# A change to a kernel

A Trainium2 kernel in Tile. Each change is traced through the code before it is run; then its result is given, and at the end why.

## The inputs

From the reference program:

~~~python
D_MODEL = 2048
BATCH = 1
SEQ = 256
DEPTH = 2
MEM_LEN = 256
CHUNK = 64
CONV_K = 4
NORM_EPS = 1e-6
L2_EPS = 1e-6
N_EVEN = (DEPTH + 1) // 2
N_ODD = DEPTH // 2
A_HEADS = 8
A_DK = 128
A_DV = D_MODEL // 2 // A_HEADS
A_QK = A_HEADS * A_DK
A_V = A_HEADS * A_DV
B_HEADS = 8
B_DK = 128
B_DV = D_MODEL // 2 // B_HEADS
B_QK = B_HEADS * B_DK
B_V = B_HEADS * B_DV
HY_SIZES = (A_QK, A_QK, A_V, A_V, B_QK, B_QK, B_V, B_V, B_HEADS, B_HEADS)
HY_PROJ = sum(HY_SIZES)
HY_MIX = A_V + B_V
SSD_DINNER = 2 * D_MODEL
SSD_HEADDIM = 64
SSD_HEADS = SSD_DINNER // SSD_HEADDIM
SSD_GROUPS = 8
SSD_DSTATE = 128
SSD_CONV_DIM = SSD_DINNER + 2 * SSD_GROUPS * SSD_DSTATE
SSD_PROJ = SSD_DINNER + SSD_CONV_DIM + SSD_HEADS
XA_HEADS = 4
XA_HEAD_DIM = 128
XA_DIM = XA_HEADS * XA_HEAD_DIM
D_FF = ((8 * D_MODEL + 3 * 256 - 1) // (3 * 256)) * 256
kernel_name = 'hybrid_hgrn2_gdn_ssd_trunk'
_drawn_inputs = setup_inputs
def setup_inputs(seed: int = 0) -> dict:
    key = jax.random.key(seed)
    ks = jax.random.split(key, 32)
    return {
        'x': _normal(ks[0], (BATCH, SEQ, D_MODEL), 1.0),
        'mem': _normal(ks[1], (BATCH, MEM_LEN, D_MODEL), 1.0),
        'norm_mix': _gain(ks[2], (DEPTH, D_MODEL)),
        'norm_xattn': _gain(ks[3], (DEPTH, D_MODEL)),
        'norm_mem': _gain(ks[4], (DEPTH, D_MODEL)),
        'norm_ffn': _gain(ks[5], (DEPTH, D_MODEL)),
        'norm_final': _gain(ks[6], (D_MODEL,)),
        'hy_w_in': _dense(ks[7], (N_EVEN, D_MODEL, HY_PROJ)),
        'hgrn_lb_logits': _normal(ks[8], (N_EVEN + 1, A_QK), 0.1),
        'hgrn_norm': _gain(ks[9], (N_EVEN, A_V)),
        'gdn_conv_w': _normal(ks[10], (N_EVEN, CONV_K, B_QK + B_QK + B_V), CONV_K ** -0.5),
        'gdn_a_log': _a_log(ks[11], (N_EVEN, B_HEADS)),
        'gdn_dt_bias': _dt_bias(ks[12], (N_EVEN, B_HEADS)),
        'gdn_norm': _gain(ks[13], (N_EVEN, B_V)),
        'hy_w_out': _dense(ks[14], (N_EVEN, HY_MIX, D_MODEL)),
        'ssd_w_in': _dense(ks[15], (N_ODD, D_MODEL, SSD_PROJ)),
        'ssd_conv_w': _normal(ks[16], (N_ODD, CONV_K, SSD_CONV_DIM), CONV_K ** -0.5),
        'ssd_conv_b': _normal(ks[17], (N_ODD, SSD_CONV_DIM), 0.02),
        'ssd_dt_bias': _dt_bias(ks[18], (N_ODD, SSD_HEADS)),
        'ssd_a_log': _a_log(ks[19], (N_ODD, SSD_HEADS)),
        'ssd_d': 1.0 + _normal(ks[20], (N_ODD, SSD_HEADS), 0.1),
        'ssd_norm': _gain(ks[21], (N_ODD, SSD_DINNER)),
        'ssd_w_out': _dense(ks[22], (N_ODD, SSD_DINNER, D_MODEL)),
        'xa_wq': _dense(ks[23], (DEPTH, D_MODEL, XA_DIM)),
        'xa_wk': _dense(ks[24], (DEPTH, D_MODEL, XA_DIM)),
        'xa_wv': _dense(ks[25], (DEPTH, D_MODEL, XA_DIM)),
        'xa_wo': _dense(ks[26], (DEPTH, XA_DIM, D_MODEL)),
        'ffn_w_gate': _dense(ks[27], (DEPTH, D_MODEL, D_FF)),
        'ffn_w_up': _dense(ks[28], (DEPTH, D_MODEL, D_FF)),
        'ffn_w_down': _dense(ks[29], (DEPTH, D_FF, D_MODEL)),
    }
def setup_inputs(seed=0):
    import zlib
    import numpy as np
    out = dict(_drawn_inputs(seed))
    spreads = {}
    factors = {'norm_xattn': 8.0,
     'norm_mem': 8.0,
     'norm_ffn': 2.794,
     'norm_final': 2.785,
     'hgrn_lb_logits': 8.0,
     'hgrn_norm': 5.421,
     'gdn_norm': 5.556,
     'ssd_conv_b': 3.218,
     'ssd_norm': 4.342}
    for name, (base, spread) in spreads.items():
        noise = np.random.default_rng([zlib.crc32(name.encode()), seed]).standard_normal(out[name].shape)
        drawn = base * np.exp(spread * noise) if base else spread * noise
        out[name] = jnp.asarray(drawn.astype(out[name].dtype))
    for name, factor in factors.items():
        out[name] = (out[name] * factor).astype(out[name].dtype)
    return out
~~~

## The kernel

This version passes the check below.

~~~python
from contextlib import ExitStack
import numpy as np
import concourse.bass as bass
import concourse.tile as tile
from concourse import mybir
from concourse._compat import with_exitstack
F32 = mybir.dt.float32
F32R = mybir.dt.float32r
U32 = mybir.dt.uint32
I32 = mybir.dt.int32
AF = mybir.ActivationFunctionType
ALU = mybir.AluOpType
AX = mybir.AxisListType
PSUM = bass.MemoryType.PSUM
P = 128
D = 2048
T = 256
KT = D // P
DFF = 5632
EPS = 1e-6
COLS = {}
_n = 0
for _name, _w in (("norm_mix", 32), ("norm_xattn", 32), ("norm_mem", 32), ("norm_ffn", 32), ("norm_final", 16),
                  ("lb", 16), ("hgrn_norm", 8), ("gdn_conv", 96), ("gdn_norm", 8),
                  ("ssd_conv", 192), ("ssd_conv_b", 48), ("ssd_norm", 32), ("ssd_d", 32),
                  ("gdn_a_log", 1), ("gdn_dt_bias", 1), ("ssd_a_log", 1), ("ssd_dt_bias", 1)):
    COLS[_name] = (_n, _w)
    _n += _w
NCOLS = _n
C_ID, C_GT, C_LE = 0, 128, 256
C_LV = 384
LEVELS = (1, 2, 4, 8, 16, 32, 64)
XT4 = [(0, 4, n, 512) for n in range(0, D, 512)]
BLOCKS = {
    "hy_w_in": [(0, KT, n, 512) for n in range(0, 8192, 512)] + [(0, KT, 8080, P)],
    "hy_w_out": [(k, 8, n, 512) for k in (0, 8) for n in range(0, D, 512)],
    "ssd_w_in": ([(0, KT, n, 512) for n in range(0, 8192, 512)] + [(0, KT, n, 256) for n in range(8192, 10240, 256)]
                 + [(0, KT, 10176, P)]),
    "ssd_w_out": [(k, KT, n, 512) for k in (0, KT) for n in range(0, D, 512)],
    "xa_wq": [(0, KT, 0, 512)], "xa_wk": [(0, KT, 0, 512)],
    "xa_wv": [(0, KT, 0, 256), (0, KT, 256, 256)],
    "xa_wo": XT4,
    "ffn_w_gate": [(0, KT, n, 512) for n in range(0, DFF, 512)],
    "ffn_w_up": [(0, KT, n, 512) for n in range(0, DFF, 512)],
    "ffn_w_down": ([(k, nk, n, 512) for k, nk in ((0, 16), (16, 16), (32, 12)) for n in range(0, 1536, 512)]
                   + [(0, 16, 1536, 512), (16, 16, 1536, 512)]
                   + [(32, 12, n, 256) for n in (1536, 1792)]),
}
FIRST = {}
for _name, _blocks in BLOCKS.items():
    _t = 0
    for _k, _nk, _c, _w in _blocks:
        FIRST[_name, _k, _c, _w] = _t
        _t += _nk * _w // 1024
BUFS = {"b2": 4, "tmp": 2, "sm": 2}
NCST = C_LV + 128 * len(LEVELS)
def constants():
    a = np.arange(P)[:, None]
    b = np.arange(P)[None, :]
    parts = [a == b, a > b, a <= b]
    for s in LEVELS:
        parts.append(((b // s) % 2 == 1) & (a // s == b // s - 1))
    return np.concatenate([p.astype(np.float32) for p in parts], axis=1)
@with_exitstack
def trunk(ctx: ExitStack, tc: tile.TileContext, A: dict, out: bass.AP, dbg=None, stop=None):
    nc = tc.nc
    pe, act, dve, pool = nc.tensor, nc.scalar, nc.vector, nc.gpsimd
    cp = ctx.enter_context(tc.tile_pool(name="const", bufs=1))
    wp = ctx.enter_context(tc.tile_pool(name="w", bufs=4))
    up = ctx.enter_context(tc.tile_pool(name="u", bufs=16))
    mp = ctx.enter_context(tc.tile_pool(name="m", bufs=1))
    dp = ctx.enter_context(tc.tile_pool(name="d", bufs=1, space=bass.MemoryType.DRAM))
    pa = ctx.enter_context(tc.tile_pool(name="pa", bufs=4, space=PSUM))
    pm = ctx.enter_context(tc.tile_pool(name="pm", bufs=4, space=PSUM))
    cols = cp.tile([P, NCOLS], F32, name="cols")
    nc.scalar.dma_start(cols[:, 0:KT], A["cols"][:, 0:KT])
    warm = cp.tile([P, 1], F32, name="warm")
    pool.memset(warm, 1.0)
    act.activation(warm, warm, AF.Square)
    cst = cp.tile([P, C_LV], F32, name="cst")
    ident = cst[:, C_ID:C_ID + P]
    le = cst[:, C_LE:C_LE + P]
    eps = cp.tile([P, 1], F32, name="eps")
    pool.memset(eps, EPS)
    mr = cp.tile([P, 2, P], F32R, name="mr")
    gt_r, ones_r = mr[:, 0, :], mr[:, 1, :]
    gt, ones = gt_r.bitcast(F32), ones_r.bitcast(F32)
    def constants_in():
        nc.sync.dma_start(cst, A["cst"][:, 0:C_LV])
        nc.sync.dma_start(cols[:, KT:], A["cols"][:, KT:])
        dve.tensor_copy(gt_r, cst[:, C_GT:C_GT + P])
        dve.tensor_scalar(ones_r, ident, 0.0, 1.0, op0=ALU.mult, op1=ALU.add)
    def col(name, i=0, n=1):
        o = COLS[name][0] + i
        return cols[:, o:o + n]
    def mm(o, lhsT, rhs, start=True, stop=True):
        pe.matmul(o, lhsT=lhsT, rhs=rhs, start=start, stop=stop, skip_group_check=True)
    def tt(e, o, a, b, op):
        e.tensor_tensor(o, a, b, op=op)
    def stt(o, a, s, b, op0, op1):
        dve.scalar_tensor_tensor(o, a, s, b, op0=op0, op1=op1)
    def t4(tag, shape, dt=F32):
        return mp.tile(shape, dt, name=tag, tag=tag, bufs=BUFS.get(tag, 1))
    def psb(shape=None):
        return pm.tile(shape or [P, 512], F32, name="mx", tag="mx")
    def log_exp_tables():
        tc.keep_in_program_order(act.preload_act_table_set("natural_log_exp_and_others"))
    def rsqrt(o, x, n, eps=EPS):
        shape = list(o.shape)
        tag = "b2" if shape[-1] > 8 else "sm"
        v, w = t4(tag, shape), t4(tag, shape)
        if isinstance(eps, float):
            dve.tensor_scalar(v, x, 1.0 / n, eps, op0=ALU.mult, op1=ALU.add)
        else:
            stt(v, x, 1.0 / n, eps, ALU.mult, ALU.add)
        dve.tensor_scalar(o.bitcast(I32), v.bitcast(I32), -0.5, float(0x5F3759DF), op0=ALU.mult, op1=ALU.add)
        for _ in range(3):
            tt(dve, w, o, o, ALU.mult)
            stt(w, w, -0.5, v, ALU.mult, ALU.mult)
            stt(o, w, 1.5, o, ALU.add, ALU.mult)
    def split(hi, lo, src):
        act.copy(hi, src)
        tt(dve, lo, src, hi.bitcast(F32), ALU.subtract)
    def wtiles(W, k0, nk, n0, n):
        step = 1024 // n
        name, layer = W
        t = FIRST[name, k0, n0, n]
        for kg in range(0, nk, step):
            raw = wp.tile([P, step, n], F32, name="wr", tag="wr", bufs=4)
            nc.sync.dma_start(raw, A[name][layer, t + kg // step].rearrange("p (k n) -> p k n", n=n))
            wh = wp.tile([P, step, n], F32R, name="wh", tag="wh")
            wl = wp.tile([P, step, n], F32R, name="wl", tag="wl")
            split(wh, wl, raw)
            for kk in range(step):
                yield kg + kk, wh[:, kk, :], wl[:, kk, :]
    def wstat(W, n0, n, u, k0=0, nk=KT):
        nt = n // P
        accs = [pa.tile([P, min(2, nt), T], F32, name="acc", tag="acc") for _ in range((nt + 1) // 2)]
        for k, wh, wl in wtiles(W, k0, nk, n0, n):
            xh, xl = u[k // 4][0][:, k % 4, :], u[k // 4][1][:, k % 4, :]
            for c in range(nt):
                o = accs[c // 2][:, c % 2, :]
                sl = slice(c * P, (c + 1) * P)
                mm(o, wh[:, sl], xh, k == 0 and c % 2 == 0, False)
                mm(o, wh[:, sl], xl, False, False)
                mm(o, wl[:, sl], xh, False, k == nk - 1)
        return accs
    def xstat(W, n0, n, u):
        accs = [pa.tile([P, n], F32, name="acc", tag="acc") for _ in range(2)]
        for k, wh, wl in wtiles(W, 0, KT, n0, n):
            for a in range(2):
                xh = u[k // 4][0][:, k % 4, a * P:(a + 1) * P]
                xl = u[k // 4][1][:, k % 4, a * P:(a + 1) * P]
                mm(accs[a], xh, wh, k == 0, False)
                mm(accs[a], xh, wl, False, False)
                mm(accs[a], xl, wh, False, k == KT - 1)
        return accs
    def utiles():
        return (up.tile([P, 4, T], F32R, name="u", tag="u"), up.tile([P, 4, T], F32R, name="u", tag="u"))
    class Lazy(list):
        def __init__(self, make):
            super().__init__()
            self.make = make
        def __getitem__(self, i):
            while len(self) <= i:
                self.make(len(self))
            return super().__getitem__(i)
    class SquareSum:
        def __init__(self):
            self.s = cp.tile([P, T], F32, name="ss", tag="ss", bufs=2)
            self.first = True
        def add(self, src):
            for i in range(2):
                q = t4("b2", [P, 2, T])
                act.activation(q, src[:, 2 * i:2 * i + 2], AF.Square)
                if self.first:
                    tt(pool, self.s, q[:, 0], q[:, 1], ALU.add)
                    self.first = False
                else:
                    tt(pool, q[:, 0], q[:, 0], q[:, 1], ALU.add)
                    tt(pool, self.s, self.s, q[:, 0], ALU.add)
        def rows(self, n, last=None):
            rB = cp.tile([P, T], F32, name="rB", tag="rB", bufs=2)
            ps = psb([P, T])
            mm(ps, ones, self.s, True, last is None)
            if last is not None:
                mm(ps, ones, last, False, True)
            if last is None:
                rsqrt(rB, ps, n)
            else:
                act.activation(rB, ps, AF.Ln, bias=eps, scale=1.0 / n)
                act.activation(rB, rB, AF.Exp, scale=-0.5)
            return rB
    class Norm:
        def __init__(self, gain, load=None, hi=act):
            self.hi = hi
            self.gain = gain
            self.u = Lazy(lambda nb: self.block(nb, load(nb))) if load else []
            self.ss = SquareSum()
            self.rB = self.r = None
        def block(self, nb, src):
            hi, lo = utiles()
            for c in range(4):
                g = col(self.gain[0], self.gain[1] + nb * 4 + c)
                if self.hi is act:
                    act.activation(hi[:, c], src[:, c], AF.Copy, scale=g)
                else:
                    dve.tensor_scalar(hi[:, c], src[:, c], g, None, op0=ALU.mult)
                stt(lo[:, c], src[:, c], g, hi[:, c].bitcast(F32), ALU.mult, ALU.subtract)
            self.u.append((hi, lo))
            self.ss.add(src)
            return hi, lo
        def column(self):
            if self.r is not None:
                return self.r
            self.r = cp.tile([P, 2], F32, name="r", tag="r", bufs=2)
            ps = psb([P, 2])
            for a in range(2):
                mm(ps[:, a:a + 1], self.ss.s[:, a * P:(a + 1) * P], ones[:, 0:1])
            rsqrt(self.r, ps, D)
            return self.r
        def row(self):
            if self.rB is None:
                self.rB = self.ss.rows(D)
            return self.rB
        def scaled(self, o, acc, n=2):
            tt(dve, o, acc, self.row().unsqueeze(1).to_broadcast([P, n, T]), ALU.mult)
    h = [cp.tile([P, 4, T], F32, name=f"h{nb}") for nb in range(4)]
    def blk(W, nb):
        return W[nb * 512:(nb + 1) * 512, :].rearrange("(k p) t -> p k t", p=P)
    def project(W, u, k0, nk, done=None, parts=None):
        for nb in range(4):
            n = 256 if nb == 3 and (W[0], k0, nb * 512, 512) not in FIRST else 512
            for c in range(0, 512, n):
                accs = wstat(W, nb * 512 + c, n, u, k0, nk)
                for i, acc in enumerate(accs):
                    j = c // 256 + i
                    hb = h[nb][:, 2 * j:2 * j + 2]
                    tt(dve, hb, hb, acc, ALU.add)
                    if parts:
                        parts(nb, j, hb)
            if done:
                done(nb)
    def softplus(o, x, shape):
        e = t4("b2", shape)
        w = t4("b2", shape)
        c = t4("b2", shape)
        act.activation(e, x, AF.Abs)
        act.activation(e, e, AF.Exp, scale=-1.0)
        dve.tensor_scalar(w, e, 1.0, None, op0=ALU.add)
        dve.tensor_scalar(c, w, -1.0, None, op0=ALU.add)
        tt(dve, c, e, c, ALU.subtract)
        act.activation(w, w, AF.Ln)
        act.activation(e, w, AF.Exp, scale=-1.0)
        tt(dve, c, c, e, ALU.mult)
        tt(dve, c, c, w, ALU.add)
        stt(o, x, 0.0, c, ALU.max, ALU.add)
    def conv(c, raw, m, w):
        act.activation(c, raw[:, m, 3:3 + T], AF.Copy, scale=w[:, 3:4])
        for i in range(3):
            stt(c, raw[:, m, i:i + T], w[:, i:i + 1], c, ALU.mult, ALU.add)
    def padded(n=4):
        raw = t4("raw", [P, 4, T + 3])
        pool.memset(raw[:, 0:n, 0:3], 0.0)
        return raw
    def decays(gs, h0, pool_e):
        gs, cj = gs
        E = t4(pool_e, [P, 4, 3, P])
        gle = []
        for a in range(2):
            g2 = t4("tmp", [P, 2, 4, P], F32R)
            for q in range(2):
                tt(pool, g2[:, q], gs[q][:, a, h0:h0 + 4].bitcast(F32).unsqueeze(2).to_broadcast([P, 4, P]),
                   le.unsqueeze(1).to_broadcast([P, 4, P]), ALU.mult)
            gle.append(g2)
        p00, p01, p11 = psb([P, 4, P]), psb([P, 4, P]), psb([P, 4, P])
        mm(p00, gt_r, gle[0][:, 0], True, False)
        mm(p00, gt_r, gle[0][:, 1], False, True)
        act.activation(E[:, :, 0, :], p00, AF.Exp)
        mm(p01, ones_r, gle[1][:, 0], True, False)
        mm(p01, ones_r, gle[1][:, 1], False, True)
        for m in range(4):
            act.activation(E[:, m, 1, :], p01[:, m], AF.Exp, bias=cj[:, h0 + m:h0 + m + 1])
        mm(p11, gt_r, gle[1][:, 0], True, False)
        mm(p11, gt_r, gle[1][:, 1], False, True)
        act.activation(E[:, :, 2, :], p11, AF.Exp)
        return E
    def decay_parts(gT, n):
        gh, gl = t4("gh", [P, 2, n], F32R), t4("gl", [P, 2, n], F32R)
        split(gh, gl, gT)
        cj = t4("cj", [P, n])
        ps = psb([P, n])
        mm(ps, gt, gT[:, 0, :])
        dve.tensor_copy(cj, ps)
        return (gh, gl), cj
    def head_norm(o_ps, gate, yT, eps):
        ms = cp.tile([P, 2, 4], F32, name="hms", tag="hms", bufs=2)
        for a in range(2):
            sq = t4("b2", [P, 4, P])
            act.activation(sq, o_ps[a], AF.Square)
            dve.tensor_reduce(ms[:, a], sq, axis=AX.X, op=ALU.add)
        rsqrt(ms, ms, P, eps)
        for a in range(2):
            y = t4("b2", [P, 4, P])
            for m in range(4):
                stt(y[:, m], o_ps[a][:, m], ms[:, a, m:m + 1], gate[:, a, m * P:(m + 1) * P], ALU.mult, ALU.mult)
            for m in range(4):
                pe.transpose(yT[m // 2][:, m % 2, a * P:(a + 1) * P], y[:, m], ident)
    def head_out(yT, norm, g):
        hi, lo = utiles()
        for m in range(4):
            w = col(norm, g * 4 + m)
            ps = yT[m // 2][:, m % 2, :]
            act.activation(hi[:, m, :], ps, AF.Copy, scale=w)
            stt(lo[:, m, :], ps, w, hi[:, m, :].bitcast(F32), ALU.mult, ALU.subtract)
        return hi, lo
    def gate_rows(N, W, n0, func=AF.Silu, tag="gate", n=512):
        o = t4(tag, [P, 2, 512])
        for c in range(0, 512, n):
            accs = xstat(W, n0 + c, n, N.u)
            r = N.column()
            for a in range(2):
                act.activation(o[:, a, c:c + n], accs[a], func, scale=r[:, a:a + 1])
                if func == AF.Sigmoid:
                    stt(o[:, a, c:c + n], accs[a], r[:, a:a + 1], o[:, a, c:c + n], ALU.mult, ALU.mult)
        return o
    def hybrid(N, nxt):
        W = ("hy_w_in", 0)
        lv = t4("big", [P, len(LEVELS) + 1, P])
        mask64 = lv[:, len(LEVELS), :].rearrange("p (a b) -> p a b", a=2)
        pool.memset(mask64, 1.0)
        pool.memset(mask64[:, :, 0:1], 0.0)
        def small_heads():
            acc = wstat(W, 8080, P, N.u)[0]
            small = t4("w", [P, T])
            sp = t4("gate", [P, T])
            na = cp.tile([P, 1], F32, name="na", tag="na", bufs=2)
            N.scaled(small.unsqueeze(1), acc, 1)
            dve.tensor_scalar(sp, small, col("gdn_dt_bias"), None, op0=ALU.add)
            act.activation(small, small, AF.Sigmoid)
            softplus(sp, sp, [P, T])
            act.activation(na, col("gdn_a_log"), AF.Exp)
            dve.tensor_scalar(sp, sp, na, -1.0, op0=ALU.mult, op1=ALU.mult)
            bt = t4("bt", [P, 2, 8])
            gT = t4("gT", [P, 2, 8])
            for a in range(2):
                ps = psb([P, 2, P])
                pe.transpose(ps[:, 0, :], small[:, a * P:(a + 1) * P], ident)
                pe.transpose(ps[:, 1, :], sp[:, a * P:(a + 1) * P], ident)
                dve.tensor_copy(bt[:, a, :], ps[:, 0, 112:120])
                dve.tensor_copy(gT[:, a, :], ps[:, 1, 120:128])
            return decay_parts(gT, 8), bt
        def conv_in(j, g, o):
            accs = wstat(W, 4096 + 1024 * j + 512 * g, 512, N.u)
            if (j, g) == (1, 0):
                constants_in()
            raw = padded()
            for i in range(2):
                N.scaled(raw[:, 2 * i:2 * i + 2, 3:3 + T], accs[i])
            for m in range(4):
                conv(o[:, m, :], raw, m, col("gdn_conv", 4 * (8 * j + 4 * g + m), 4))
        d_m, d_x, d_t = [dp.tile([8, P + 1, P], F32, name=f"scratch{i}", tag=f"scratch{i}") for i in range(3)]
        def square(d, a):
            return d[4 * a:4 * a + 4, 0:P, :].rearrange("m j i -> j m i")
        def blocks(d):
            v = d.rearrange("x r c -> x (r c)").rearrange("x (b q) -> x b q", b=8)[:, :, 0:16 * P]
            return v.rearrange("x b (r c) -> x b r c", c=P)[:, :, :, 0:16]
        def levels_in():
            nc.sync.dma_start(lv[:, 0:len(LEVELS)], A["cst"][:, C_LV:NCST].rearrange("p (l n) -> p l n", n=P))
            zero = t4("b2", [P, 4, P])
            pool.memset(zero, 0.0)
            for d in (d_x, d_t):
                for a in range(2):
                    nc.gpsimd.dma_start(square(d, a), zero)
        heads = []
        def gdn(g):
            kq = t4("kq", [P, 4, 2, T])
            nps = psb([P, 2, 2, 4])
            E = None
            for j, dst in ((1, 0), (0, 1)):
                c = kq[:, :, dst, :]
                conv_in(j, g, c)
                if not heads:
                    heads.extend(small_heads())
                if E is None:
                    E = decays(heads[0], 4 * g, "D")
                    for b in (0, 2):
                        tt(pool, E[:, :, b, :], E[:, :, b, :], le.unsqueeze(1).to_broadcast([P, 4, P]), ALU.mult)
                act.activation(c, c, AF.Silu)
                sq = t4("tmp", [P, 4, T])
                act.activation(sq, c, AF.Square)
                for a in range(2):
                    for m in range(4):
                        mm(nps[:, dst, a, m:m + 1], sq[:, m, a * P:(a + 1) * P], ones[:, 0:1])
            if g == 0:
                levels_in()
            nv, rk = t4("nv", [P, 2, 2, 4]), t4("rk", [P, 2, 4])
            dve.tensor_scalar(nv, nps, EPS, None, op0=ALU.add)
            rsqrt(rk, nps[:, 0], 1)
            tt(dve, nv[:, 0], nv[:, 0], rk, ALU.mult)
            tt(dve, rk, rk, rk, ALU.mult)
            tt(dve, rk, rk, heads[1][:, :, 4 * g:4 * g + 4], ALU.mult)
            dve.tensor_scalar(nv[:, 1], nv[:, 1], EPS * P, None, op0=ALU.mult)
            c = t4("cv", [P, 4, T])
            conv_in(2, g, c)
            act.activation(c, c, AF.Silu)
            v = t4("vt", [P, 2, 4, P])
            for a in range(2):
                ps = psb([P, 4, P])
                for m in range(4):
                    pe.transpose(ps[:, m], c[:, m, a * P:(a + 1) * P], ident)
                tt(dve, v[:, a], ps, nv[:, 0, a].unsqueeze(2).to_broadcast([P, 4, P]), ALU.mult)
            gate = gate_rows(N, W, 7168 + 512 * g)
            M = t4("MD", [P, 4, 3, P])
            for m in range(4):
                p0 = psb([P, 2, 2, P])
                mm(p0, kq[:, m, 0, 0:P], kq[:, m])
                p1 = psb([P, 2, P])
                mm(p1, kq[:, m, 0, P:T], kq[:, m, :, P:T])
                b0, b1 = rk[:, 0, m:m + 1], rk[:, 1, m:m + 1]
                stt(M[:, m, 0:2], p0[:, 0], b0, E[:, m, 0:2], ALU.mult, ALU.mult)
                stt(M[:, m, 2], p1[:, 0], b1, E[:, m, 2], ALU.mult, ALU.mult)
                stt(E[:, m, 0:2], p0[:, 1], b0, E[:, m, 0:2], ALU.mult, ALU.mult)
                stt(E[:, m, 2], p1[:, 1], b1, E[:, m, 2], ALU.mult, ALU.mult)
            for a in range(2):
                nc.gpsimd.dma_start(square(d_m, a), M[:, :, 2 * a, :])
            U = t4("b2", [64, 16, 16])
            nc.gpsimd.dma_start(U, blocks(d_m))
            x = t4("b2", [64, 2, 16, 16])
            w = t4("b2", [64, 16, 16])
            pool.memset(x, 0.0)
            pool.memset(x[:, 0].rearrange("p a b -> p (a b)")[:, ::17], 1.0)
            for k in range(15):
                n, r = 15 - k, k + 1
                o, e = x[:, 0, 0:r, r:16], w[:, 0:r, r:16]
                tt(dve, e, x[:, 0, 0:r, k:r].to_broadcast([64, r, n]),
                   U[:, k:r, r:16].to_broadcast([64, r, n]), ALU.mult)
                tt(dve, o, o, e, ALU.subtract)
            dve.tensor_copy(x[:, 1].rearrange("p a b -> p b a"), x[:, 0])
            X = t4("X", [P, 2, 4, P])
            XT = t4("XT", [P, 2, 4, P])
            for q, (d, t) in enumerate(((d_x, X), (d_t, XT))):
                nc.gpsimd.dma_start(blocks(d), x[:, q])
                for a in range(2):
                    nc.gpsimd.dma_start(t[:, a], square(d, a))
            for li, s in enumerate(LEVELS):
                if s < 16:
                    continue
                mb = lv[:, li, :].unsqueeze(1).to_broadcast([P, 4, P])
                for a in range(2):
                    B = t4("b2", [P, 4, P])
                    tt(pool, B, M[:, :, 2 * a, :], mb, ALU.mult)
                    ps = psb([P, 4, P])
                    for m in range(4):
                        mm(ps[:, m], B[:, m], XT[:, a, m])
                    R = t4("b2", [P, 4, P])
                    act.copy(R, ps)
                    pX = psb([P, 4, P])
                    for m in range(4):
                        mm(pX[:, m], R[:, m], X[:, a, m])
                    if s < 64:
                        pT = psb([P, 4, P])
                        for m in range(4):
                            mm(pT[:, m], X[:, a, m], R[:, m])
                    tt(dve, X[:, a], X[:, a], pX, ALU.subtract)
                    if s < 64:
                        tt(dve, XT[:, a], XT[:, a], pT, ALU.subtract)
            w = t4("w", [P, 2, 4, P])
            ps = psb([P, 4, P])
            for m in range(4):
                mm(ps[:, m], X[:, 0, m], v[:, 0, m])
            act.copy(w[:, 0], ps)
            ps = psb([P, 4, P])
            for m in range(4):
                mm(ps[:, m], M[:, m, 1], w[:, 0, m])
            tt(dve, v[:, 1], v[:, 1], ps, ALU.subtract)
            ps = psb([P, 4, P])
            for m in range(4):
                mm(ps[:, m], X[:, 1, m], v[:, 1, m])
            act.copy(w[:, 1], ps)
            return finish(g, w, gate, lambda m: E[:, m, 0], lambda m: E[:, m, 1], lambda m: E[:, m, 2], "gdn_norm", nv[:, 1])
        def finish(g, v, gate, S00, S01, S11, norm, eps):
            os = [psb([P, 4, P]) for _ in range(2)]
            for m in range(4):
                mm(os[0][:, m], S00(m), v[:, 0, m])
            for m in range(4):
                mm(os[1][:, m], S01(m), v[:, 0, m], True, False)
                mm(os[1][:, m], S11(m), v[:, 1, m], False, True)
            yT = [psb([P, 2, T]) for _ in range(2)]
            head_norm(os, gate, yT, eps)
            return head_out(yT, norm, g)
        def hgrn(g):
            kq = t4("kq", [P, 2, 4, T])
            lf = t4("tmp", [P, 4, T])
            accs = wstat(W, 1024 + 512 * g, 512, N.u)
            fs = t4("raw", [P, 4, T])
            for i in range(2):
                N.scaled(fs[:, 2 * i:2 * i + 2], accs[i])
            act.activation(lf, fs, AF.Sigmoid)
            act.activation(fs, fs, AF.Sigmoid, scale=-1.0)
            for m in range(4):
                dve.tensor_scalar(kq[:, 0, m], fs[:, m], lb[:, 1, 4 * g + m:4 * g + m + 1], None, op0=ALU.mult)
            accs = wstat(W, 512 * g, 512, N.u)
            fs = t4("raw", [P, 4, T])
            for i in range(2):
                N.scaled(fs[:, 2 * i:2 * i + 2], accs[i])
            act.activation(kq[:, 1], fs, AF.Sigmoid)
            tt(dve, kq[:, 1], kq[:, 1], fs, ALU.mult)
            gate = gate_rows(N, W, 3072 + 512 * g, AF.Sigmoid)
            G = t4("cv", [P, 4, T])
            for m in range(4):
                l0, l1 = lb[:, 0, 4 * g + m:4 * g + m + 1], lb[:, 1, 4 * g + m:4 * g + m + 1]
                act.activation(lf[:, m], lf[:, m], AF.Ln, bias=l0, scale=l1)
                for a in range(2):
                    sl = slice(a * P, (a + 1) * P)
                    dve.tensor_tensor_scan(G[:, m, sl], lv[:, len(LEVELS), :], lf[:, m, sl], 0.0,
                                           op0=ALU.mult, op1=ALU.add)
            k, q = kq[:, 0], kq[:, 1]
            S = t4("D", [P, 12, P])
            for i in range(2):
                ps = psb([P, 4, P])
                for x in range(4):
                    m, a = i * 2 + x // 2, x % 2
                    sl = slice(a * P, (a + 1) * P)
                    mm(ps[:, x], k[:, m, sl], q[:, m, sl])
                tt(dve, S[:, 4 * i:4 * i + 4], ps, ident.unsqueeze(1).to_broadcast([P, 4, P]), ALU.mult)
            for li, s in enumerate(LEVELS):
                nb = 1024 // (2 * s)
                vw = lambda t: t.rearrange("p h (b two s) -> p (h b) two s", two=2, s=s)
                Xl = t4("tmp", [P, 4, T])
                Xv, Gv = vw(Xl), vw(G)
                ref = Gv[:, :, 0, s - 1:s].to_broadcast([P, nb, s])
                tt(dve, Xv[:, :, 0, :], ref, Gv[:, :, 0, :], ALU.subtract)
                if s < 64:
                    tt(dve, Xv[:, :, 1, :], Gv[:, :, 1, :], ref, ALU.subtract)
                    act.activation(Xl, Xl, AF.Exp)
                else:
                    act.activation(Xv[:, :, 0, :], Xv[:, :, 0, :], AF.Exp)
                    act.activation(Xv[:, :, 1, :], Gv[:, :, 1, :], AF.Exp)
                tt(pool, Xv[:, :, 0, :], Xv[:, :, 0, :], vw(k)[:, :, 0, :], ALU.mult)
                tt(pool, Xv[:, :, 1, :], Xv[:, :, 1, :], vw(q)[:, :, 1, :], ALU.mult)
                ps = psb([P, 8, 64])
                for x in range(8):
                    m, a = x // 2, x % 2
                    xa = Xl[:, m, a * P:(a + 1) * P]
                    mm(ps[:, x].rearrange("p (b s) -> p b s", s=s), xa,
                       xa.rearrange("p (b two s) -> p b two s", two=2, s=s)[:, :, 1, :])
                right = lambda t: t.rearrange("p x (b two s) -> p x b two s", two=2, s=s)[:, :, :, 1, :]
                msk = right(lv[:, li, :].unsqueeze(1))
                dve.copy_predicated(right(S[:, 0:8]), msk.to_broadcast([P, 8, 64 // s, s]).bitcast(U32),
                                    ps.rearrange("p x (b s) -> p x b s", s=s))
            Xl = t4("tmp", [P, 4, T])
            G4 = G.rearrange("p h (a two s) -> p h a two s", a=2, two=2)
            tt(dve, G4[:, :, :, 1, :], G4[:, :, :, 1, :], G4[:, :, :, 0, 63:64].to_broadcast([P, 4, 2, 64]), ALU.add)
            tt(dve, Xl[:, :, 0:P], G[:, :, P - 1:P].to_broadcast([P, 4, P]), G[:, :, 0:P], ALU.subtract)
            act.activation(Xl[:, :, 0:P], Xl[:, :, 0:P], AF.Exp)
            act.activation(Xl[:, :, P:T], G[:, :, P:T], AF.Exp)
            tt(pool, Xl[:, :, 0:P], Xl[:, :, 0:P], k[:, :, 0:P], ALU.mult)
            tt(pool, Xl[:, :, P:T], Xl[:, :, P:T], q[:, :, P:T], ALU.mult)
            ps = psb([P, 4, P])
            for m in range(4):
                mm(ps[:, m], Xl[:, m, 0:P], Xl[:, m, P:T])
            act.copy(S[:, 8:12], ps)
            v = gate_rows(N, W, 2048 + 512 * g, AF.Copy, "vt").rearrange("p a (m d) -> p a m d", m=4)
            return finish(g, v, gate, lambda m: S[:, 2 * m], lambda m: S[:, 8 + m], lambda m: S[:, 2 * m + 1],
                          "hgrn_norm", EPS)
        yb = [gdn(0), gdn(1)]
        lg = col("lb", 0, 16)
        mx = cp.tile([P, 8], F32, name="lbm")
        e2 = cp.tile([P, 2, 8], F32, name="lbe")
        lb = cp.tile([P, 2, 8], F32, name="lbs")
        tt(dve, mx, lg[:, 0:8], lg[:, 8:16], ALU.max)
        tt(dve, e2, lg.rearrange("p (r c) -> p r c", r=2), mx.unsqueeze(1).to_broadcast([P, 2, 8]), ALU.subtract)
        act.activation(e2, e2, AF.Exp)
        tt(dve, mx, e2[:, 0], e2[:, 1], ALU.add)
        dve.reciprocal(mx, mx)
        tt(dve, lb[:, 0], e2[:, 0], mx, ALU.mult)
        dve.tensor_scalar(lb[:, 1], lb[:, 0], -1.0, 1.0, op0=ALU.mult, op1=ALU.add)
        ya = [hgrn(0), hgrn(1)]
        Wo = ("hy_w_out", 0)
        project(Wo, yb, 8, 8)
        project(Wo, ya, 0, 8, lambda nb: nxt.block(nb, h[nb]))
    def xattn(layer, N, nxt):
        accs = wstat(("xa_wq", layer), 0, 512, N.u)
        q = t4("cv", [P, 4, T])
        for i in range(2):
            N.scaled(q[:, 2 * i:2 * i + 2], accs[i])
        def load_mem(nb):
            raw = wp.tile([P, 4, T], F32, name="wr", tag="wr", bufs=4)
            nc.sync.dma_start(raw, blk(A["memT"], nb))
            return raw
        M = Norm(("norm_mem", 16 * layer), load_mem)
        M.u[3]
        M.row()
        M.column()
        accs = wstat(("xa_wk", layer), 0, 512, M.u)
        k = t4("X", [P, 4, T])
        for i in range(2):
            M.scaled(k[:, 2 * i:2 * i + 2], accs[i])
        pT = [t4(tg, [P, 4, T]) for tg in ("D", "MD")]
        pr = t4("kq", [P, 2, 4, T])
        sc = float(P) ** -0.5
        for a in range(2):
            mx = cp.tile([P, 4], F32, name="xmx", tag="xmx", bufs=2)
            sm = cp.tile([P, 4], F32, name="xsm", tag="xsm", bufs=2)
            for i in range(2):
                ps = psb([P, 2, T])
                for x in range(2):
                    m = 2 * i + x
                    mm(ps[:, x], q[:, m, a * P:(a + 1) * P], k[:, m])
                dve.tensor_reduce(mx[:, 2 * i:2 * i + 2], ps, axis=AX.X, op=ALU.max)
                dve.tensor_scalar(mx[:, 2 * i:2 * i + 2], mx[:, 2 * i:2 * i + 2], -sc, None, op0=ALU.mult)
                for x in range(2):
                    m = 2 * i + x
                    act.activation(pr[:, a, m], ps[:, x], AF.Exp, bias=mx[:, m:m + 1], scale=sc,
                                   accum_out=sm[:, m:m + 1])
            dve.reciprocal(sm, sm)
            for m in range(4):
                dve.tensor_scalar(pr[:, a, m], pr[:, a, m], sm[:, m:m + 1], None, op0=ALU.mult)
            for b in range(2):
                ps = psb([P, 4, P])
                for m in range(4):
                    pe.transpose(ps[:, m], pr[:, a, m, b * P:(b + 1) * P], ident)
                dve.tensor_copy(pT[b][:, :, a * P:(a + 1) * P], ps)
        v = gate_rows(M, ("xa_wv", layer), 0, AF.Copy, "XT", 256)
        hi, lo = utiles()
        for i in range(2):
            ps = psb([P, 2, T])
            for x in range(2):
                m = 2 * i + x
                for b in range(2):
                    mm(ps[:, x], v[:, b, m * P:(m + 1) * P], pT[b][:, m], x == 0 and b == 0, b == 1)
            split(hi[:, 2 * i:2 * i + 2], lo[:, 2 * i:2 * i + 2], ps)
        project(("xa_wo", layer), [(hi, lo)], 0, 4, lambda nb: nxt.block(nb, h[nb]))
    def ffn(layer, N, done=None, parts=None):
        b0 = 0
        for nblk in (4, 4, 3):
            hid = []
            for b in range(b0, b0 + nblk):
                hi, lo = utiles()
                ga = wstat(("ffn_w_gate", layer), 512 * b, 512, N.u)
                sg = []
                for i in range(2):
                    s = t4("b2", [P, 2, T])
                    N.scaled(s, ga[i])
                    act.activation(s, s, AF.Silu)
                    tt(pool, s, s, N.rB.unsqueeze(1).to_broadcast([P, 2, T]), ALU.mult)
                    sg.append(s)
                ua = wstat(("ffn_w_up", layer), 512 * b, 512, N.u)
                for i in range(2):
                    tt(dve, sg[i], sg[i], ua[i], ALU.mult)
                    split(hi[:, 2 * i:2 * i + 2], lo[:, 2 * i:2 * i + 2], sg[i])
                hid.append((hi, lo))
            last = b0 + nblk == 11
            project(("ffn_w_down", layer), hid, 4 * b0, 4 * nblk, done if last else None, parts if last else None)
            b0 += nblk
    def ssd(N, nxt):
        W = ("ssd_w_in", 0)
        acc = wstat(W, 10176, P, N.u)[0]
        dtc = t4("w", [P, T])
        gc = t4("gate", [P, T])
        na = cp.tile([P, 1], F32, name="na", tag="na", bufs=2)
        N.scaled(dtc.unsqueeze(1), acc, 1)
        dve.tensor_scalar(dtc, dtc, col("ssd_dt_bias"), None, op0=ALU.add)
        softplus(dtc, dtc, [P, T])
        act.activation(na, col("ssd_a_log"), AF.Exp)
        dve.tensor_scalar(gc, dtc, na, -1.0, op0=ALU.mult, op1=ALU.mult)
        dt = t4("dt", [P, 2, 64])
        gT = t4("gT", [P, 2, 64])
        for a in range(2):
            ps = psb([P, 2, P])
            pe.transpose(ps[:, 0, :], dtc[:, a * P:(a + 1) * P], ident)
            pe.transpose(ps[:, 1, :], gc[:, a * P:(a + 1) * P], ident)
            dve.tensor_copy(dt[:, a, :], ps[:, 0, 64:128])
            dve.tensor_copy(gT[:, a, :], ps[:, 1, 64:128])
        gs = decay_parts(gT, 64)
        ssa = SquareSum()
        def bc(g2):
            t = t4("vt", [P, 2, 2, T])
            raw = padded()
            for j in range(2):
                acc = wstat(W, 8192 + 1024 * j + 256 * g2, 256, N.u)[0]
                N.scaled(raw[:, 2 * j:2 * j + 2, 3:3 + T], acc)
                for x in range(2):
                    b = 32 + 8 * j + 2 * g2 + x
                    conv(t[:, j, x, :], raw, 2 * j + x, col("ssd_conv", 4 * b, 4))
                    act.activation(t[:, j, x, :], t[:, j, x, :], AF.Silu, bias=col("ssd_conv_b", b))
            return t
        def group(g, bct):
            Bt, Ct = bct[:, 0, g % 2, :], bct[:, 1, g % 2, :]
            cb = t4("b2", [P, 3, P])
            p0 = psb([P, 2, P])
            mm(p0, Bt[:, 0:P], Ct)
            p1 = psb([P, P])
            mm(p1, Bt[:, P:T], Ct[:, P:T])
            tt(dve, cb[:, 0], p0[:, 0], le, ALU.mult)
            act.copy(cb[:, 1], p0[:, 1])
            tt(dve, cb[:, 2], p1, le, ALU.mult)
            accs = wstat(W, 4096 + 512 * g, 512, N.u)
            raw = padded()
            for i in range(2):
                N.scaled(raw[:, 2 * i:2 * i + 2, 3:3 + T], accs[i])
            xc = t4("cv", [P, 4, T])
            for m in range(4):
                conv(xc[:, m], raw, m, col("ssd_conv", 4 * (4 * g + m), 4))
                act.activation(xc[:, m], xc[:, m], AF.Silu, bias=col("ssd_conv_b", 4 * g + m))
            xd = t4("w", [P, 2, 8, 64])
            for a in range(2):
                ps = psb([P, 8, 64])
                for m in range(4):
                    pe.transpose(ps[:, 2 * m:2 * m + 2, :].rearrange("p a b -> p (a b)"),
                                 xc[:, m, a * P:(a + 1) * P], ident)
                tt(dve, xd[:, a], ps, dt[:, a, 8 * g:8 * g + 8].unsqueeze(2).to_broadcast([P, 8, 64]), ALU.mult)
            y = t4("X", [P, 4, T])
            for half in range(2):
                E = decays(gs, 8 * g + 4 * half, ("D", "MD")[half])
                tt(pool if half else dve, E, E, cb.unsqueeze(1).to_broadcast([P, 4, 3, P]), ALU.mult)
                ps = psb([P, 2, T])
                for m in range(4):
                    hd = 4 * half + m
                    o = ps[64 * (m % 2):64 * (m % 2) + 64, m // 2, :]
                    mm(o, xd[:, 0, hd], E[:, m, 0:2].rearrange("p a b -> p (a b)"), m // 2 == 0, False)
                    mm(o[:, P:T], xd[:, 1, hd], E[:, m, 2], False, True)
                for x in range(2):
                    m = 2 * half + x
                    stt(y[:, m], xc[:, m], col("ssd_d", 4 * g + m), ps[:, x], ALU.mult, ALU.add)
            accs = wstat(W, 512 * g, 512, N.u)
            z = t4("gate", [P, 4, T])
            for i in range(2):
                N.scaled(z[:, 2 * i:2 * i + 2], accs[i])
            act.activation(z, z, AF.Silu)
            tt(dve, y, y, z, ALU.mult)
            hi, lo = utiles()
            for m in range(4):
                w = col("ssd_norm", 4 * g + m)
                act.activation(hi[:, m], y[:, m], AF.Copy, scale=w)
                stt(lo[:, m], y[:, m], w, hi[:, m].bitcast(F32), ALU.mult, ALU.subtract)
            ssa.add(y)
            return hi, lo
        Wo = ("ssd_w_out", 0)
        ys = []
        for g in range(4):
            if g % 2 == 0:
                bct = bc(g // 2)
            ys.append(group(g, bct))
        kp = t4("kq", [P, 2, 2, 2, T])
        part = [t4("XT", [P, 2, 2, T]), t4("big", [P, 2, 2, T]), kp[:, 0], kp[:, 1]]
        for nb in range(4):
            accs = wstat(Wo, nb * 512, 512, ys)
            for i in range(2):
                act.copy(part[nb][:, i], accs[i])
        ys = []
        for g in range(4, 8):
            if g % 2 == 0:
                bct = bc(g // 2)
            ys.append(group(g, bct))
        rB = ssa.rows(2 * D).unsqueeze(1).to_broadcast([P, 2, T])
        for nb in range(4):
            accs = wstat(Wo, nb * 512, 512, ys, KT)
            for i in range(2):
                p, hb = part[nb][:, i], h[nb][:, 2 * i:2 * i + 2]
                tt(dve, p, p, accs[i], ALU.add)
                tt(dve, p, p, rB, ALU.mult)
                tt(dve, hb, hb, p, ALU.add)
            nxt.block(nb, h[nb])
    def load_x(nb):
        if nb == 0:
            nc.sync.dma_start(h[nb][:, 0:2], blk(A["xT"], nb)[:, 0:2])
            nc.scalar.dma_start(h[nb][:, 2:4], blk(A["xT"], nb)[:, 2:4])
        else:
            nc.sync.dma_start(h[nb], blk(A["xT"], nb))
        return h[nb]
    N0 = Norm(("norm_mix", 0), load_x, dve)
    N0.u[0]
    def dump_h(name):
        if dbg and name in dbg:
            for nb in range(4):
                nc.sync.dma_start(blk(dbg[name], nb), h[nb])
    N1 = Norm(("norm_xattn", 0))
    hybrid(N0, N1)
    dump_h("h0")
    if stop == 0:
        return
    N2 = Norm(("norm_ffn", 0))
    xattn(0, N1, N2)
    dump_h("h1")
    if stop == 1:
        return
    N3 = Norm(("norm_mix", 16))
    ffn(0, N2, lambda nb: N3.block(nb, h[nb]))
    dump_h("h2")
    if stop == 2:
        return
    N4 = Norm(("norm_xattn", 16))
    ssd(N3, N4)
    dump_h("h3")
    if stop == 3:
        return
    N5 = Norm(("norm_ffn", 16))
    xattn(1, N4, N5)
    dump_h("h4")
    if stop == 4:
        return
    fs = SquareSum()
    hw = [t4(tg, [P, 2, 2, T]) for tg in ("XT", "w", "gate", "vt")]
    rest = []
    def final(nb, i, hb):
        if nb == 2 and i == 0:
            log_exp_tables()
        q = t4("b2", [P, 2, T])
        act.activation(q, hb, AF.Square)
        e = dve if nb == 3 else pool
        if nb == 0 and i == 0:
            tt(e, fs.s, q[:, 0], q[:, 1], ALU.add)
        else:
            tt(e, q[:, 0], q[:, 0], q[:, 1], ALU.add)
            if nb == 3 and i == 1:
                rest.append(q[:, 0])
            else:
                tt(e, fs.s, fs.s, q[:, 0], ALU.add)
        for c in range(2):
            w = col("norm_final", 4 * nb + 2 * i + c)
            if nb < 3:
                act.activation(hw[nb][:, i, c], hb[:, c], AF.Copy, scale=w)
            else:
                dve.tensor_scalar(hw[nb][:, i, c], hb[:, c], w, None, op0=ALU.mult)
    ffn(1, N5, None, final)
    dump_h("h5")
    rB = fs.rows(D, rest[0]).unsqueeze(1).to_broadcast([P, 2, T])
    for nb in range(4):
        for i in range(2):
            tt(pool if (nb, i) in ((1, 1), (3, 0)) else dve, hw[nb][:, i], hw[nb][:, i], rB, ALU.mult)
            nc.sync.dma_start(blk(out, nb)[:, 2 * i:2 * i + 2], hw[nb][:, i])
def layout(inputs):
    f = {k: np.asarray(v) for k, v in inputs.items()}
    def c(a):
        return a.reshape(-1, P).T
    def at(a, p0):
        z = np.zeros((P, 1), np.float32)
        z[p0:p0 + a.size, 0] = a.reshape(-1)
        return z
    def cw(a):
        k, n = a.shape
        return a.reshape(k, n // P, P).transpose(2, 1, 0).reshape(P, -1)
    def tiles(w):
        k, n = w.shape
        return w.reshape(-1, 1024 // n, P, n).transpose(0, 2, 1, 3).reshape(-1, P, 1024)
    parts = {
        "norm_mix": c(f["norm_mix"]), "norm_xattn": c(f["norm_xattn"]), "norm_mem": c(f["norm_mem"]),
        "norm_ffn": c(f["norm_ffn"]),
        "norm_final": c(f["norm_final"]), "lb": c(f["hgrn_lb_logits"]), "hgrn_norm": c(f["hgrn_norm"][0]),
        "gdn_conv": cw(f["gdn_conv_w"][0]), "gdn_norm": c(f["gdn_norm"][0]), "ssd_conv": cw(f["ssd_conv_w"][0]),
        "ssd_conv_b": c(f["ssd_conv_b"][0]), "ssd_norm": c(f["ssd_norm"][0]),
        "ssd_d": c(np.repeat(f["ssd_d"][0], 64)),
        "gdn_a_log": at(f["gdn_a_log"], 120), "gdn_dt_bias": at(f["gdn_dt_bias"], 120),
        "ssd_a_log": at(f["ssd_a_log"], 64), "ssd_dt_bias": at(f["ssd_dt_bias"], 64),
    }
    cols = np.concatenate([parts[n] for n in COLS], axis=1)
    arrays = {"xT": f["x"][0].T, "memT": f["mem"][0].T, "cols": cols, "cst": constants()}
    for n, blocks in BLOCKS.items():
        arrays[n] = np.stack([np.concatenate([tiles(w[P * k:P * (k + nk), c:c + m]) for k, nk, c, m in blocks])
                              for w in f[n]])
    return {n: np.ascontiguousarray(a) for n, a in arrays.items()}
def kernel(**inputs):
    import concourse.bacc as bacc
    from concourse.bass_utils import run_bass_kernel_spmd
    arrays = layout(inputs)
    nc = bacc.Bacc("TRN2", target_bir_lowering=False, num_devices=1)
    A = {n: nc.dram_tensor(f"in_{n}", a.shape, mybir.dt.from_np(a.dtype), kind="ExternalInput").ap()
         for n, a in arrays.items()}
    out = nc.dram_tensor("out", (D, T), F32, kind="ExternalOutput").ap()
    with tile.TileContext(nc, schedule_with_timeline_sim=True) as tc:
        trunk(tc, A, out)
    r = run_bass_kernel_spmd(nc, [{f"in_{n}": a for n, a in arrays.items()}], core_ids=[0])
    return np.ascontiguousarray(r.results[0]["out"].T).reshape(1, T, D)
~~~

## The check

Each version is built for the chip and then run in the instruction-level simulator with its race detector on. The run must end, and the outputs must be finite and agree with the reference within bounds. A version can fail by a data race, a semaphore race, a deadlock, NaN or inf, wrong values, a read of memory that it has not written, or a refusal by the build. The simulator fills memory that was never written with NaN and refuses most reads of bytes that still belong to an earlier tile. Tile gives a tile its slot at its first write; tiles of one tag take their slots in the order in which the code first writes them, while other ready work may be reordered; a deadlock over slots is found when the kernel is built.

## Change 1, to the kernel above

~~~diff
--- before.py
+++ after.py
@@ -195,7 +195,8 @@
         def __init__(self, gain, load=None, hi=act):
             self.hi = hi
             self.gain = gain
-            self.u = Lazy(lambda nb: self.block(nb, load(nb))) if load else []
+            self.load = load
+            self.u = Lazy(self.loaded) if load else []
             self.ss = SquareSum()
             self.rB = self.r = None
         def block(self, nb, src):
@@ -210,6 +211,12 @@
             self.u.append((hi, lo))
             self.ss.add(src)
             return hi, lo
+        def loaded(self, nb):
+            self.block(nb, self.load(nb))
+            if nb == 3:
+                self.row()
+                if self.hi is act:
+                    self.column()
         def column(self):
             if self.r is not None:
                 return self.r
@@ -590,9 +597,6 @@
             nc.sync.dma_start(raw, blk(A["memT"], nb))
             return raw
         M = Norm(("norm_mem", 16 * layer), load_mem)
-        M.u[3]
-        M.row()
-        M.column()
         accs = wstat(("xa_wk", layer), 0, 512, M.u)
         k = t4("X", [P, 4, T])
         for i in range(2):
~~~

### Trace

1. The diff, hunk by hunk.
 - `Norm.__init__` stores `self.load`, and the Lazy maker becomes the bound method `self.loaded`.
 - The new `loaded(nb)` runs `block` and, at `nb == 3`, calls `row()`. With `hi is act` it also calls `column()`. The `row()` and `column()` calls touch tags rB, r, b2 and sm, plus a PSUM tile of tag mx each.
 - `xattn` loses `M.u[3]`, `M.row()` and `M.column()`, so the mem blocks now load inside the xa_wk `wstat`.

2. Does the Lazy mechanism still advance? `while len(self) <= i: self.make(len(self))` calls `loaded(len)`, and `block` runs `self.u.append((hi, lo))`. Each call therefore grows the list by one. `row()` and `column()` read `self.ss.s`, never `self.u`, so there is no recursion. `self.load` and `self.ss` are set before any index is taken. Python control flow is sound.

3. Which Norms use it? Only those with a `load`: N0 = `Norm(("norm_mix", 0), load_x, dve)` and M in each of the two `xattn` calls. N1 to N5 keep a plain list filled through `nxt.block`.

4. M's order in `wstat(("xa_wk", layer), 0, 512, M.u)`. With n = 512, step = 2. At k=0 a weight `wr` is loaded and split, then `u[0]` calls `load_mem(0)`, which takes another `wr`. At k=4, 8 and 12 the same happens for blocks 1 to 3. Can four `wr` slots lock? The weight raw is consumed by `split` before the yield. The mem raw is consumed by its own `block`, which issues before any matmul that needs it. Each release depends only on earlier work.

5. M's other slots. `up` has 16: N1.u holds 8, whose last reader is the xa_wq matmuls, and M.u takes 8, so these fit. At k=12 `rows` takes an mx bank from `pm`, while the open accumulators are two tiles of `pa`. Two live tiles never share a bank, so the open group's written bits are untouched by the new start matmul. `column()` uses `ps` [P,2] in another mx tile, and its two starts write disjoint columns with nothing accumulated afterwards. rB and r have two buffers each, for N1 and M. By now `ones` has long been written. This site closes.

6. N0's first trips. `N0.u[0]` runs `loaded(0)`: load_x, block, squares on act, sum on pool. No row. In `hybrid`, `gdn(0)` starts with `(1, 0)`, so `conv_in(1, 0, c)` begins:
 `accs = wstat(W, 4096 + 1024 * j + 512 * g, 512, N.u)`
 `if (j, g) == (1, 0): constants_in()`
 At k=0..3 `u[0]` exists. At k=4 `loaded(1)` runs and at k=8 `loaded(2)` runs. At k=12 `u[3]` runs `loaded(3)`, hence `self.row()`.

7. What does that `row()` read? `rows(D)` with last None emits `mm(ps, ones, self.s, True, True)`, then `rsqrt(rB, ps, n)`. `self.s` is complete, since blocks 0 to 3 are added. Who writes `ones`? It is `ones_r.bitcast(F32)`, where `ones_r = mr[:, 1, :]`. The only write is `dve.tensor_scalar(ones_r, ident, 0.0, 1.0, ...)` inside `constants_in()`. No memset or DMA to `mr` exists outside that function.

8. Is `constants_in()` traced before k=12 of that `wstat`? Its only call is the line after the `wstat` returns, and `hybrid` begins earlier with memsets on `lv` alone. So the matmul on `ones` comes before the first write of `mr` in code order. Before the change the first `row()` came from `N.scaled(raw[...])`, after `constants_in()`. Could reordering put the write first? A read traced ahead of a write yields an ordering of write after read, never the reverse. The matmul therefore finds bytes that nothing has written on every schedule.

9. Does `hi is act` spare N0? It skips only `column()`, since N0 passes dve; `self.row()` stands outside that condition. Later, `N.scaled` finds `self.rB` set and reuses the spoiled rB, so nothing recomputes it.

10. Ranking. M's moved loads and norms hold up. The N0 read of `mr[:, 1, :]` by the row-sum matmul is certain and early, within the first projection. NaN downstream through rB would be a consequence; the first event is the read of a tile that has no earlier write. The forecast is a read of never-written memory, with a small chance that it is reported at build or as NaN.

Verdict before the run: it reads memory that it has not written, or goes out of bounds (chance of passing: 2 in 100).

### Result

The version read memory that it had not written, or went out of bounds.

~~~text
RuntimeError: Attempt to read data for sbuf tensor mr_83 (id: 10) accessed memory that's uninitialized
~~~

## Trying a fix

Steps 7 and 8 found this fault: mr_83 in the message is the tile mr, whose ones half the new self.row() reads for N0. The repair must write it first. Calling constants_in() before the first conv_in projection does so and keeps the early row.

~~~diff
--- before.py
+++ after.py
@@ -359,7 +359,7 @@
             return decay_parts(gT, 8), bt
         def conv_in(j, g, o):
-            accs = wstat(W, 4096 + 1024 * j + 512 * g, 512, N.u)
             if (j, g) == (1, 0):
                 constants_in()
+            accs = wstat(W, 4096 + 1024 * j + 512 * g, 512, N.u)
             raw = padded()
             for i in range(2):
~~~

Both halves of mr are now written before block 3 asks for the row sum, so its matmul waits on real data. The moved loads fill single-buffer tiles only, and cols[:, KT:] is disjoint from the gains N0 reads. The row takes one mx bank and two b2 slots, all freed by work that precedes them. The remaining risk is a hidden slot fault in the interleaved memory blocks, where wr has four slots; this looks small. Chance of passing: 92 in 100.

The patched version passed the check.

The run confirms that the write of `ones` now comes before N0's early read, in the simulator; the patched version was not run on a chip. The patch cures the fault and keeps all of change 1. It gives up the place of the two constant loads on the sync queue behind the traced weight loads of the first projection. The code shows no second place to mend.

## Why change 1 failed

The deciding rule is that a dependency tracked in program order can make a write follow an earlier read, but cannot put it first. It follows from the code, and the runs agree. Before the change, N0's first `row()` came from `N.scaled`, after `conv_in` had called `constants_in()`; that order alone protected the row-sum matmul.

A chip would be harmed (not run): the matmul would multiply by whatever SBUF held, and the cached `self.rB` would scale every N0 projection that uses it.

The trace in hindsight. The forecast was right, and by the real cause: steps 7 and 8 decide the case and hold. Two side remarks are false. Step 3 says that N1 to N5 are filled "through `nxt.block`"; N3 is filled by the lambda passed to `ffn`, which calls `N3.block` directly, and its list is plain all the same. Step 5 says "rB and r have two buffers each, for N1 and M". Each tag has two buffers, but N1 never takes an `r`; in `xattn` only M calls `column()`. The earlier holder of `r` is N0, through `gate_rows`, in the first `xattn`, and the first call's M in the second. The closure is unaffected. The patched version still makes M's norms inside the xa_wk `wstat`, so its pass agrees with steps 4 and 5: the build found no deadlock over slots, and the values were right, in the simulator only.

To carry over. When a call is moved into a lazy loader, list every object that uses the loader and find, for each, the earliest point in traced order at which it fires; then check that each constant the call reads is written before that point.
